# A change to a kernel

A Trainium2 kernel in raw Bass. Each change is traced through the code before it is run; then its result is given, and at the end why.

## The inputs

From the reference program:

~~~python
D_MODEL = 1024
BATCH = 1
SEQ = 256
DEPTH = 2
N_MIXERS = 2
EPS = 1e-6
GLA_HEADS = 4
GLA_DK = D_MODEL // 2 // GLA_HEADS
GLA_DV = D_MODEL // GLA_HEADS
GLA_GATE_RANK = 16
GLA_GATE_NORM = 16.0
GLA_CHUNK = 64
GLA_IN = 2 * GLA_HEADS * GLA_DK + 2 * GLA_HEADS * GLA_DV + GLA_GATE_RANK
MOBA_HEADS = 8
MOBA_HD = D_MODEL // MOBA_HEADS
MOBA_BLOCK = 256
MOBA_TOPK = 3
MOBA_QCHUNK = 64
MOBA_IN = 3 * MOBA_HEADS * MOBA_HD
ROPE_THETA = 10000.0
D_FF = 4 * D_MODEL
N_GLA_LAYERS = (DEPTH + 1) // 2
N_MOBA_LAYERS = DEPTH // 2
kernel_name = "hybrid_gla_moba_adaln_trunk"
_drawn_inputs = setup_inputs
def setup_inputs(seed: int = 0) -> dict:
    key = jax.random.key(seed)
    ks = jax.random.split(key, 20)
    D = D_MODEL
    nrm = lambda k, shape, fan_in: jax.random.normal(k, shape, jnp.float32) * (fan_in ** -0.5)
    x = jax.random.normal(ks[0], (BATCH, SEQ, D), jnp.float32)
    c = jax.random.normal(ks[1], (BATCH, D), jnp.float32)
    positions = jnp.broadcast_to(jnp.arange(SEQ, dtype=jnp.int32), (BATCH, SEQ))
    return {
        "x": x,
        "c": c,
        "positions": positions,
        "ada_w": nrm(ks[2], (DEPTH, D, 6 * D), D),
        "ada_b": 0.01 * jax.random.normal(ks[3], (DEPTH, 6 * D), jnp.float32),
        "norm_mix_g": 1.0 + 0.05 * jax.random.normal(ks[4], (DEPTH, D), jnp.float32),
        "norm_mlp_g": 1.0 + 0.05 * jax.random.normal(ks[5], (DEPTH, D), jnp.float32),
        "gla_w_in": nrm(ks[6], (N_GLA_LAYERS, D, GLA_IN), D),
        "gla_w_gate_up": nrm(ks[7], (N_GLA_LAYERS, GLA_GATE_RANK, GLA_HEADS * GLA_DK), GLA_GATE_RANK),
        "gla_b_gate": 0.01 * jax.random.normal(ks[8], (N_GLA_LAYERS, GLA_HEADS * GLA_DK), jnp.float32),
        "gla_onorm_g": 1.0 + 0.05 * jax.random.normal(ks[9], (N_GLA_LAYERS, GLA_DV), jnp.float32),
        "gla_w_out": nrm(ks[10], (N_GLA_LAYERS, GLA_HEADS * GLA_DV, D), GLA_HEADS * GLA_DV),
        "moba_w_in": nrm(ks[11], (N_MOBA_LAYERS, D, MOBA_IN), D),
        "moba_q_norm_g": 1.0 + 0.05 * jax.random.normal(ks[12], (N_MOBA_LAYERS, MOBA_HD), jnp.float32),
        "moba_k_norm_g": 1.0 + 0.05 * jax.random.normal(ks[13], (N_MOBA_LAYERS, MOBA_HD), jnp.float32),
        "moba_w_out": nrm(ks[14], (N_MOBA_LAYERS, MOBA_HEADS * MOBA_HD, D), MOBA_HEADS * MOBA_HD),
        "mlp_w1": nrm(ks[15], (DEPTH, D, D_FF), D),
        "mlp_w2": nrm(ks[16], (DEPTH, D_FF, D), D_FF),
    }
def setup_inputs(seed=0):
    import zlib
    import numpy as np
    out = dict(_drawn_inputs(seed))
    spreads = {}
    factors = {'gla_b_gate': 8.0, 'moba_q_norm_g': 8.0, 'moba_k_norm_g': 8.0}
    for name, (base, spread) in spreads.items():
        noise = np.random.default_rng([zlib.crc32(name.encode()), seed]).standard_normal(out[name].shape)
        drawn = base * np.exp(spread * noise) if base else spread * noise
        out[name] = __import__('jax').numpy.asarray(drawn.astype(out[name].dtype))
    for name, factor in factors.items():
        out[name] = (out[name] * factor).astype(out[name].dtype)
    return out
~~~

## The kernel

This version passes the check below. Parts that the changes do not touch are left out, as marked.

~~~python
from contextlib import ExitStack
import concourse.bass as bass
from concourse import mybir
F32 = mybir.dt.float32
F32R = mybir.dt.float32r
I32 = mybir.dt.int32
ALU = mybir.AluOpType
ACT = mybir.ActivationFunctionType
X_AXIS = mybir.AxisListType.X
P = 128
TB = 2
COLS = 512
RAW = 4
SPLIT = 4
UNIT = 1024
ADA_ACC = 8
L = 64
# ... lines 18 to 21 left out
def trunk_kernel(nc, x_d, c_d, pos_d, ada_w, ada_b, mix_g, mlp_g, gla_in, gla_up, gla_bg, gla_og,
                 gla_out, moba_in, moba_qg, moba_kg, moba_out, w1_d, w2_d, eye_d, keep_d, amask_d,
                 restart_d, invf_d, out_d):
    DEPTH, D = mix_g.shape
    KC = D // P
    SEQ = x_d.shape[1]
    RANK, HDK = gla_up.shape[1:]
    DV = gla_og.shape[1]
    GH = gla_out.shape[1] // DV
    DK = HDK // GH
    NCH = SEQ // L
    HD = moba_qg.shape[1]
    MH = D // HD
    NJ = w1_d.shape[2] // COLS
    HC = COLS // P
    assert (SEQ, D, DK, HD, DV) == (TB * P, 1024, P, P, 256) and D == 2 * COLS and 2 * GH == MH
    MIX_BLOCKS = 8
# ... lines 39 to 44 stand in the diff
    with ctx:
        def sb(name, shape, dt=F32):
            return ctx.enter_context(nc.sbuf_tensor(name, shape, dt))
        def sem(name):
            return ctx.enter_context(nc.semaphore(name))
        w_raw = sb("w_raw", [P, RAW, 2, UNIT])
        w_hi = sb("w_hi", [P, SPLIT, UNIT], F32R)
        w_lo = sb("w_lo", [P, SPLIT, UNIT], F32R)
        ada_raw = sb("ada_raw", [P, 2, KC // 2, COLS])
        ada_acc = sb("ada_acc", [P, ADA_ACC, COLS])
        x = sb("x", [P, TB, D])
        a_hi = sb("a_hi", [P, KC, SEQ], F32R)
        a_lo = sb("a_lo", [P, KC, SEQ], F32R)
        m_hi = sb("m_hi", [P, HC, SEQ], F32R)
        m_lo = sb("m_lo", [P, HC, SEQ], F32R)
        gates = sb("gates", [P, 2, D])
        eye = sb("eye", [P, P])
        keep = sb("keep", [P, P], I32)
# ... lines 63 to 68 stand in the diff
        eps = sb("eps", [P, 1])
        onorm = sb("onorm", [P, DV])
        amask = sb("amask", [P, 3 * P])
        glr_w = sb("glr_w", [P, KC, RANK])
        glr_up = sb("glr_up", [RANK, HDK])
        glrT = sb("glrT", [RANK, SEQ])
        dec = sb("dec", [P, GH, NCH])
        pos_i = sb("pos_i", [P, TB], I32)
# ... lines 77 to 110 left out
        restart = area(12 * K1, GH * NCH, L)
# ... lines 112 to 123 left out
        c_rows = area(2 * K1, P)[0:KC]
        ada_pre = [area((4 + 2 * i) * K1, KC // 2, COLS) for i in range(4)]
        ada_row = [area(13 * K1, 2, COLS)[0:97], area(10 * K1, 2, COLS)[0:97]]
        ps = ctx.enter_context(nc.psum_tensor("ps", [P, 8, COLS], F32))
        S_SS, S_LN, S_R0, S_V, S_B, S_RS = 0, 8, 16, 24, 32, 40
        S_O = 48
        S_B2 = (S_O, 160)
# ... lines 131 to 138 stand in the diff
        set_up = sem("set_up")
        ada_sw_in = [sem(f"ada_sw_in{i}") for i in range(2)]
        ada_pre_in = [sem(f"ada_pre_in{i}") for i in range(4)]
        ada_pe = sem("ada_pe")
        row_ok = sem("row_ok")
# ... lines 144 to 146 left out
        mod_T, mod_red, mod_ok = sem("mod_T"), sem("mod_red"), sem("mod_ok")
# ... lines 148 to 152 left out
        ahi_ok, a_ok = sem("ahi_ok"), sem("a_ok")
        in_out = sem("in_out")
# ... lines 155 to 171 left out
        C_MIX, C_MLP = 0, DEPTH * KC
        C_BG = C_MLP + DEPTH * KC
        C_AB = C_BG + GH
        N_ROWS = C_AB + DEPTH * 4 * KC
        N_VEC = 3 + 2 * DEPTH
        ADA_FIRST = ADA_PE[0]
# ... lines 178 to 182 left out
        def tile(tb):
            return slice(tb * P, (tb + 1) * P)
        def acc_slot(b):
            return (b + 4) % ADA_ACC
        def in_bank(n, tb):
            return 4 + 2 * (n % 2) + tb
# ... lines 189 to 195 left out
        def ada_part(b, half):
            l, n = b // 12, b % 12
            src = ada_w[l, half * 4 * P:(half + 1) * 4 * P, n * COLS:(n + 1) * COLS]
# ... lines 199 to 207 stand in the diff
                                    ).then_inc(ada_sw_in[half], 16)
            for l, first, end in ((0, 5, 12), (1, 0, 7)):
                with pool.Fori(first, end) as n:
# ... lines 211 to 213 left out
            with pool.Fori(7, 11) as n:
                for half in range(2):
                    pool.wait_ge(ada_pe, 2 * n - 2 * 7 + 8 + half + 1)
# ... lines 217 to 221 left out
        def _(sp):
            def load_ada(b, half):
                if b == 3:
                    sp.wait_ge(ada_pe, half + 1)
                sp.dma_start(ada_raw[:, half], ada_part(b, half)).then_inc(ada_in[half], 16)
            def load_pre(i, b):
                for half in range(2):
                    sp.dma_start(ada_pre[2 * i + half], ada_part(b, half)).then_inc(ada_pre_in[2 * i + half], 16)
            def load_piece(m, slot, src):
                if not (isinstance(m, int) and m < RAW):
                    sp.wait_ge(lo_made, 2 * (m - RAW) + 2)
                dst = w_raw[:, slot]
                if src.shape[1] == COLS:
                    dst = dst.rearrange("p u (k n) -> p (u k) n", k=2)
# ... lines 236 to 270 stand in the diff
                    sp.dma_start(pos_i[:, :], pos_d[0, :].rearrange("(b p) -> p b", p=P)).then_inc(tab_in, 16)
                sp.dma_start(r_w[:, 7, 0:HD // 2], invf_d.to_broadcast([P, HD // 2])).then_inc(tab_in, 16)
                sp.dma_start(r_w[:, 6, 0:HD], moba_qg.to_broadcast([P, HD])).then_inc(tab_in, 16)
# ... lines 274 to 293 stand in the diff
                base = mlp_base[l] // 2
                def w1(j, d, m, slot):
                    load_piece(m, slot, w1_d[l, 4 * d * P:4 * (d + 1) * P, bass.ds(j * COLS, COLS)])
                def w2(j, d, m, slot):
                    load_piece(m, slot, w2_d[l, bass.ds(j * COLS + 2 * d * P, 2 * P), :])
# ... lines 299 to 316 left out
            for tb in range(TB):
                sp.wait_ge(x_new, 2 * (2 * DEPTH - 1) + tb + 1)
                sp.dma_start(out_d[0, tb * P:(tb + 1) * P, :], x[:, tb]).then_inc(out_sem, 16)
            sp.wait_ge(out_sem, TB * 16)
        @block.tensor
        def _(pe):
            mm, tr = nc.tensor.matmul, nc.tensor.transpose
            def three(out, hi, lo, slot, wc, first, last):
                mm(out, hi, w_hi[:, slot, wc], start=first, stop=False)
                mm(out, hi, w_lo[:, slot, wc], start=False, stop=False)
                return mm(out, lo, w_hi[:, slot, wc], start=False, stop=last)
            def project(u0, banks, a_wait=None, side={}):
                for u in range(4):
                    pe.wait_ge(lo_made, u0 + u + 1)
                    if a_wait is not None:
                        pe.wait_ge(a_ok, a_wait + u + 1)
                    for k in range(2):
                        for tb in range(TB):
                            z = three(ps[:, banks[tb], :], a_hi[:, 2 * u + k, tile(tb)],
                                      a_lo[:, 2 * u + k, tile(tb)], u, slice(k * COLS, (k + 1) * COLS),
                                      u == 0 and k == 0, u == 3 and k == 1)
                    z.then_inc(unit_used, 1)
                    if u in side:
                        side[u]()
            def project_tiles(u0, banks, a_wait=None, side={}, y_done=False):
                for tb in range(TB):
                    for u in range(4):
                        if tb == 0:
                            pe.wait_ge(lo_made, u0 + u + 1)
                        if a_wait is not None:
                            pe.wait_ge(a_ok, a_wait + 4 * tb + u + 1)
# ... lines 348 to 350 left out
                        if tb == 1:
                            z.then_inc(unit_used, 1)
# ... lines 353 to 364 left out
            def ada_rows(b, half, bank):
                if b in (0, 3):
                    raw = ada_raw[:, half]
                    pe.wait_ge(ada_in[half], 16 if b == 0 else 32)
                elif b < 4:
                    raw = ada_pre[2 * (2 - b) + half]
                    pe.wait_ge(ada_pre_in[2 * (2 - b) + half], 16)
                else:
                    raw = ada_raw[:, half]
                    pe.wait_ge(ada_sw_in[half], 16 * (b - 3))
                for k in range(4):
                    z = mm(ps[32 * k:32 * k + 1, bank, :], c_act[:, 4 * half + k:4 * half + k + 1], raw[:, k],
                           start=half == 0, stop=half == 1)
                z.then_inc(ada_pe, 1)
            def ada_cols(i, bank, c0=0):
# ... lines 380 to 386 stand in the diff
                mm(ps[:, bank, :], ones[:, :], ada_acc[:, acc_slot(b)], start=True, stop=True).then_inc(gate_p, 1)
            def turn_norm(v, tb):
                pe.wait_ge(xn_ok, 2 * v + tb + 1)
                if v > 0 and tb == 1:
                    pe.wait_ge(a_ok, A_NORM[v] + 4)
                for k in range(KC):
                    bank, at = chunk_at(v, k)
                    z = tr(ps[:, bank, at + tb * P:at + (tb + 1) * P], xn[:, tb, k * P:(k + 1) * P], eye[:, :])
# ... lines 395 to 411 stand in the diff
                pe.wait_ge(in_out, 10 + 2 * pair)
                pe.wait_ge(ot_ok, pair + 1)
# ... lines 414 to 419 left out
            def out_project(l, side={}):
                v = 2 * l + 1
                def turn():
                    pe.wait_ge(a_ok, A_OUT[l] + 4)
                    pe.wait_ge(mod_red, 4 + v)
# ... lines 425 to 429 left out
            def mlp(l):
# ... lines 431 to 439 left out
                def up(u0, side={}, first=False):
                    for u in range(4):
                        pe.wait_ge(lo_made, u0 + u + 1)
# ... lines 443 to 451 left out
                        z.then_inc(unit_used, 1)
                        if u in side:
                            side[u]()
                def down(u0, j, first):
                    for u in range(4):
                        pe.wait_ge(lo_made, u0 + u + 1)
# ... lines 458 to 463 left out
                        z.then_inc(unit_used, 1)
# ... lines 465 to 478 left out
                for tb in range(TB if l + 1 < DEPTH else 1):
                    for u in range(4):
                        if tb == 0:
                            pe.wait_ge(lo_made, u0 + u + 1)
# ... lines 483 to 487 left out
                        if tb == 1:
                            z.then_inc(unit_used, 1)
# ... lines 490 to 493 left out
                        if l + 1 < DEPTH and (tb, u) == (1, 3):
                            pe.wait_ge(gate_ok, 4 * l + 4)
                            pe.wait_ge(mod_red, 4 + v + 1)
                            turn_norm(v + 1, 0)
                for h in range(2 if l + 1 == DEPTH else 0):
                    for u in range(4):
                        z = three(ps[:, y_bank(1, h, 1), :], m_hi[:, u, tile(1)], m_lo[:, u, tile(1)],
                                  u, slice(h * COLS, (h + 1) * COLS), False, u == 3)
                        if h == 1:
                            z.then_inc(unit_used, 1)
                    if h == 0:
                        z.then_inc(y_ok, 1)
            def gla():
                def glr():
                    pe.wait_ge(glr_in, 32)
# ... lines 509 to 511 left out
                def logits():
# ... lines 513 to 523 left out
                def turn_k():
                    pe.wait_ge(in_out, 2)
                    turn_tok(0, 2, kT_p)
                def turn_q():
                    pe.wait_ge(in_out, 4)
                    pe.wait_ge(z_ok, 1)
                    turn_tok(1, 0, qT_p)
                def turn_tail():
# ... lines 532 to 536 left out
                def scores():
# ... lines 538 to 543 left out
                def update(h):
                    if h == 0:
                        pe.wait_ge(att_ok, 1)
                        pe.wait_ge(kt_ok, 1)
                        pe.wait_ge(in_out, 6)
                    elif h >= 2:
                        pe.wait_ge(in_out, 8)
                        pe.wait_ge(st_ok, h - 1)
                    for c in range(NCH - 1):
                        q = slice(64 * (c % 2), 64 * (c % 2) + 64)
                        z = mm(ps[:, 2 * (h % 2) + c % 2, (c // 2) * DV:(c // 2 + 1) * DV],
                               k_tail[q, c // 2, h, :], g_v[q, c // 2, h * DV:(h + 1) * DV], start=True, stop=True)
                    z.then_inc(u_p, 1)
                def output(pair):
                    pe.wait_ge(st_ok, 3 + pair)
                    for tb in range(TB):
                        for h in (2 * pair, 2 * pair + 1):
                            o = ps[:, 2 * pair + tb, (h % 2) * DV:(h % 2 + 1) * DV]
                            z = mm(o, att[:, tb, h, :], g_v[:, tb, h * DV:(h + 1) * DV], start=True, stop=True)
                            for c in (2 * tb, 2 * tb + 1):
                                if c == 0:
                                    continue
                                q = slice(64 * (c % 2), 64 * (c % 2) + 64)
# ... lines 567 to 591 stand in the diff
                    fin_gate(4 + i, 2 + i)
            def moba():
                def gate1():
                    pe.wait_ge(a_ok, A_NORM[2] + 8)
                    for i in range(2):
# ... lines 597 to 603 stand in the diff
                def turn_rot(n):
                    pe.wait_ge(rot_ok, n + 1)
                    if n == 0:
# ... lines 607 to 614 left out
                def scores(h):
                    if h == 0:
                        pe.wait_ge(mod_red, 4 + 3)
# ... lines 618 to 638 left out
                sides = [{}, {0: gate1}] + [{3: (lambda n=n: turn_rot(n))} for n in range(4)]
# ... lines 640 to 643 left out
                for n in range(6):
                    if n >= 2:
                        pe.wait_ge(in_out, 12 + 2 * (n - 1))
# ... lines 647 to 654 left out
                for i in range(MH + LAG_V):
# ... lines 656 to 661 left out
                    if i == LAG_V:
                        pe.wait_ge(in_out, 24)
# ... lines 664 to 666 left out
            tr(ps[:, 4, 0:KC], c_rows[:, :], eye[0:KC, 0:KC]).then_inc(c_T, 1)
# ... lines 668 to 677 left out
        def _(act):
            A = nc.scalar.activation
            steps = [0]
            def link(ins):
                steps[0] += 1
                ins.then_inc(act_step, 1)
                act.wait_ge(act_step, steps[0])
            def hi(u, c, round_):
                if c % 2 == 0:
                    act.wait_ge(raw_in[c // 2], 16 * round_ + 16)
                if not (isinstance(u, int) and u < SPLIT):
                    act.wait_ge(unit_used, u - SPLIT + 1)
                A(w_hi[:, c % SPLIT], w_raw[:, c // 2, c % 2], ACT.Copy).then_inc(hi_made, 1)
            def hi_at(u):
# ... lines 692 to 699 stand in the diff
                A(xn[:, tb], x[:, tb], ACT.Square, accum_out=stat[:, S_SS + i:S_SS + i + 1]).then_inc(ss_ok, 1)
                act.wait_ge(ss_ok, i + 1)
                A(stat[:, S_LN + i:S_LN + i + 1], stat[:, S_SS + i:S_SS + i + 1], ACT.Ln, scale=1.0 / D,
                  bias=eps[:, :]).then_inc(ln_ok, 1)
                act.wait_ge(ln_ok, i + 1)
                A(stat[:, S_R0 + i:S_R0 + i + 1], stat[:, S_LN + i:S_LN + i + 1], ACT.Exp, scale=-0.5
                  ).then_inc(r0_ok, 1)
            def modulate(v, ts, i0, quarters=range(4)):
                l, s = v // 2, v % 2
                for q in quarters:
# ... lines 710 to 712 left out
                    bank, at = chunk_at(v, k)
                    A(hT[:, k, ts], ps[:, bank, at + ts.start:at + ts.stop], ACT.Identity,
                      scale=modc[:, l, 2 * s + 1, k:k + 1], bias=modc[:, l, 2 * s, k:k + 1]).then_inc(hA_ok, 1)
                    act.wait_ge(hA_ok, i0 + q + 1)
                    act.wait_ge(hD_ok, i0 + q + 1)
                    A(a_hi[:, k:k + 2, ts], hT[:, k:k + 2, ts], ACT.Copy).then_inc(ahi_ok, 1)
            def ada_out(i):
# ... lines 720 to 726 stand in the diff
                act.wait_ge(mod_ok, 2 + v)
                for q in quarters:
                    act.wait_ge(xT_ok, i0 + 2 * (q // 2) + 2)
                    for k in (2 * q, 2 * q + 1):
                        bank, at = chunk_at(v, k)
                        z = A(hT[:, k, ts], ps[:, bank, at + ts.start:at + ts.stop], ACT.Identity,
                              scale=modc[:, l, 2 * s + 1, k:k + 1], bias=modc[:, l, 2 * s, k:k + 1])
                    z.then_inc(hA_ok, 1)
# ... lines 735 to 751 stand in the diff
                squares(v, 0)
                for u in range(3):
                    hi_at(u0 + u)
# ... lines 755 to 759 left out
            def o_hi(l):
                for q in range(4):
# ... lines 762 to 768 stand in the diff
                def glr():
                    act.wait_ge(glr_p, 1)
                    A(glrT[:, :], ps[0:RANK, 0, 0:SEQ], ACT.Copy).then_inc(glr_ok, 1)
                def softplus():
                    act.wait_ge(z_ok, 1)
                    link(A(g_t, g_t, ACT.Exp))
                    A(g_t, g_t, ACT.Ln, bias=1.0).then_inc(ez_ok, 1)
                def decays():
                    act.wait_ge(G_ok, 1)
                    A(g_i, g_s, ACT.Exp, scale=-1.0 / 16).then_inc(eG_ok, 1)
                    A(g_t, g_t, ACT.Exp, scale=1.0 / 16).then_inc(eG_ok, 1)
                    A(g_e, g_s, ACT.Exp, scale=1.0 / 16).then_inc(eG_ok, 1)
# ... lines 781 to 793 left out
                def o_root():
                    act.wait_ge(oss_ok, 8)
                    link(A(stat[:, S_O + 8:S_O + 16], stat[:, S_O:S_O + 8], ACT.Ln, scale=1.0 / DV, bias=eps[:, :]))
                    A(stat[:, S_O + 16:S_O + 24], stat[:, S_O + 8:S_O + 16], ACT.Exp, scale=-0.5).then_inc(or0_ok, 1)
# ... lines 798 to 800 left out
                    nc.scalar.preload_act_table_set(SETS_LN_EXP)
                def k_in():
# ... lines 803 to 810 stand in the diff
                    (4, 3): [lambda: read_in(0, 3, [g_v[:, tb, COLS:D] for tb in range(TB)])],
                    (5, 2): [lambda: o_squares(0)],
                    (5, 3): [lambda: o_squares(1), o_root],
                    (6, 0): [silu_set,
                             lambda: read_in(0, 4, [silu_r[:, tb, 0:COLS] for tb in range(TB)], ACT.Silu)],
                    (6, 2): [lambda: read_in(0, 5, [silu_r[:, tb, COLS:D] for tb in range(TB)], ACT.Silu)],
# ... lines 817 to 824 left out
            def moba():
                def stats(n):
# ... lines 827 to 833 left out
                    act.wait_ge(in_out, 12 + 2 * n + 2)
# ... lines 835 to 842 left out
                    A(stat[:, st + 16:st + 24], stat[:, st + 8:st + 16], ACT.Exp, scale=-0.5).then_inc(br0_ok, 1)
# ... lines 844 to 872 left out
                def read_pT(h):
# ... lines 874 to 876 left out
                    A(b_pT[:, h % 4], ps[:, 2 + h % 2, 0:3 * P], ACT.Copy).then_inc(pT_ok, 1)
# ... lines 878 to 886 left out
            def mlp(l):
                base, m0 = mlp_base[l], l * NJ
                def relus():
                    act.wait_ge(unit_used, base + 4)
                    for tb in range(TB):
                        A(relu[:, tb], ps[:, tb, :], ACT.Relu).then_inc(relu_ok, 1)
                def squares_of(j, b, src):
                    if not (isinstance(j, int) and m0 + j == 0):
                        act.wait_ge(m_ok, 2 * (m0 + j) - 1 + b)
                    A(sq[:, 2 * b:2 * b + 2], src, ACT.Square).then_inc(sq_ok, 1)
# ... lines 897 to 900 left out
                def hidden(j, u_done):
                    act.wait_ge(unit_used, u_done)
                    act.wait_ge(sq_ok, 2 * (m0 + j))
                    for b in range(2):
                        A(relu_c[:, 2 * b:2 * b + 2], ps[:, 2 * b:2 * b + 2, 0:SEQ], ACT.Relu).then_inc(relu_ok, 1)
# ... lines 906 to 927 left out
            def sines():
# ... lines 929 to 931 left out
                A(r_w[:, 4:6, 0:n], r_w[:, 2:4, 0:n], ACT.Sin).then_inc(sc_ok, 1)
# ... lines 933 to 935 left out
            A(c_act[:, :], ps[:, 4, 0:KC], ACT.Silu).then_inc(c_ok, 1)
            nc.scalar.preload_act_table_set(SETS_LN_EXP)
            act.wait_ge(set_up, 2)
# ... lines 939 to 949 left out
        def _(dve):
            V = nc.vector
            steps = [0]
            def link(ins):
                steps[0] += 1
                ins.then_inc(dve_step, 1)
                dve.wait_ge(dve_step, steps[0])
            def lo(u, c):
                dve.wait_ge(hi_made, u + 1)
                V.tensor_tensor(w_lo[:, c % SPLIT], w_raw[:, c // 2, c % 2], w_hi[:, c % SPLIT].bitcast(F32),
                                ALU.subtract).then_inc(lo_made, 1)
# ... lines 961 to 975 left out
            def first_mods(i, b, bank):
                vec, h = b // 2, slice(4 * (b % 2), 4 * (b % 2) + 4)
                m = modc[:, 0, vec, h]
                dve.wait_ge(col_T, i + 1)
                at = C_AB + vec * KC + h.start
                V.tensor_tensor(m, ps[:, bank, 0:4], cols[:, at:at + 4], ALU.add).then_inc(mod_red, 1)
                if vec == 1:
                    dve.wait_ge(mod_red, i + 1)
                    g = C_MIX + h.start
                    V.scalar_tensor_tensor(m, m, 1.0, cols[:, g:g + 4], op0=ALU.add, op1=ALU.mult
                                           ).then_inc(mod_ok, 1)
            def mods(v, bank):
# ... lines 988 to 992 left out
                at = C_AB + (4 * l + 2 * s) * KC
                V.tensor_tensor(modc[:, l, 2 * s:2 * s + 2].rearrange("p a k -> p (a k)"), ps[:, bank, 0:2 * KC],
                                cols[:, at:at + 2 * KC], ALU.add).then_inc(mod_red, 1)
                dve.wait_ge(mod_red, 4 + v)
                g = (C_MLP if s else C_MIX) + l * KC
                m = modc[:, l, 2 * s + 1]
# ... lines 999 to 1005 stand in the diff
            def newton(r, v, b, r0):
                link(V.tensor_tensor(b, v, r0, ALU.mult))
                link(V.tensor_tensor(b, b, r0, ALU.mult))
                link(V.tensor_scalar(b, b, -0.5, 1.5, ALU.mult, ALU.add))
                link(V.tensor_tensor(r, r0, b, ALU.mult))
# ... lines 1011 to 1019 left out
            def modulate(v, ts, i0, a0, quarters=range(4), after=None):
                l, s = v // 2, v % 2
                dve.wait_ge(mod_ok, 2 + v if v else 1 + quarters[0] // 2)
                def odd(q):
                    k = 2 * q + 1
                    bank, at = chunk_at(v, k)
                    dve.wait_ge(xT_ok, i0 + 2 * (q // 2) + 2)
                    V.tensor_scalar(hT[:, k, ts], ps[:, bank, at + ts.start:at + ts.stop],
# ... lines 1028 to 1030 left out
                for q in quarters:
                    if q + 1 in quarters:
                        odd(q + 1)
                    a_low(a0 + q, q, hT[:, 2 * q:2 * q + 2, ts], ts)
# ... lines 1035 to 1041 stand in the diff
                V.tensor_copy(cols[:, 0:N_ROWS], ps[:, 5, 0:N_ROWS]).then_inc(vec_ok, 1)
                dve.wait_ge(vec_ok, 1)
                for i in range(2):
                    first_mods(i, ADA_FIRST[i], 4 + i)
                modulate(0, slice(0, SEQ), 0, 0, range(2), lo_at)
# ... lines 1047 to 1053 stand in the diff
                V.memset(ps[:, 0, :], 0.0).then_inc(set_up, 1)
            def norm(v):
                l, s = v // 2, v % 2
                u0 = (mix_base, mlp_base)[s][l]
# ... lines 1058 to 1061 left out
                dve.wait_ge(unit_used, u0)
# ... lines 1063 to 1074 left out
            def a_low(i, q, src, ts):
                dve.wait_ge(ahi_ok, i + 1)
                V.tensor_tensor(a_lo[:, 2 * q:2 * q + 2, ts], src, a_hi[:, 2 * q:2 * q + 2, ts].bitcast(F32),
                                ALU.subtract).then_inc(a_ok, 1)
# ... lines 1079 to 1088 left out
            def out_project(l):
# ... lines 1090 to 1093 left out
                dve.wait_ge(unit_used, mix_base[l] + 28)
# ... lines 1095 to 1099 left out
            def gla():
                def logits():
# ... lines 1102 to 1107 left out
                def cumulate():
                    dve.wait_ge(ez_ok, 1)
                    dve.wait_ge(con_in, 64)
# ... lines 1111 to 1115 left out
                    V.tensor_tensor(g_t.rearrange("p h (c i) -> p (h c) i", i=L),
                                    G[:, :, L - 1:L].to_broadcast([P, GH * NCH, L]), G, ALU.subtract).then_inc(G_ok, 1)
                def keys():
# ... lines 1119 to 1125 left out
                def queries():
# ... lines 1127 to 1134 left out
                def zero():
# ... lines 1136 to 1157 left out
                def normed(pair):
                    r = stat[:, S_O + 40:S_O + 48]
                    for tb in range(TB):
                        for h in (2 * pair, 2 * pair + 1):
                            z = V.scalar_tensor_tensor(o_tok[:, tb, h * DV:(h + 1) * DV],
                                                       ps[:, 2 * pair + tb, (h % 2) * DV:(h % 2 + 1) * DV],
                                                       r[:, 4 * tb + h:4 * tb + h + 1], onorm[:, :],
                                                       op0=ALU.mult, op1=ALU.mult)
                    z.then_inc(on_ok, 1)
                def gated(pair):
                    cs = slice(pair * COLS, (pair + 1) * COLS)
                    dve.wait_ge(in_out, 10 + 2 * pair)
                    dve.wait_ge(on_ok, pair + 1)
                    for tb in range(TB):
# ... lines 1172 to 1184 stand in the diff
                        lo_at(mix_base[0] + 4 * n + u)
                        for t in tasks.get((n, u), []):
                            t()
# ... lines 1188 to 1196 left out
            def moba():
                def cosines(n):
# ... lines 1199 to 1201 left out
                    dve.wait_ge(in_out, 12 + 2 * n + 2)
                    t = tab[:, 1 - n % 2, 0].rearrange("p (a d) -> p a d", a=TB)
                    for tb in range(TB):
                        V.tensor_tensor(b_t[:, tb].rearrange("p (h d) -> p h d", h=4),
                                        b_tok[n % 2][:, tb].rearrange("p (h d) -> p h d", h=4),
                                        t[:, tb:tb + 1].to_broadcast([P, 4, HD]), ALU.mult).then_inc(dve_step, 1)
                        steps[0] += 1
                def rotate(n):
                    t = tab[:, 1 - n % 2, 1].rearrange("p (a s d) -> p a s d", a=TB, s=2)
                    for tb in range(TB):
                        src = b_tok[n % 2][:, tb].rearrange("p (h s d) -> p h s d", h=4, s=2)
# ... lines 1213 to 1219 left out
                def scale(n):
# ... lines 1221 to 1227 left out
                    V.tensor_tensor(b_r.rearrange("p a (h d) -> p (a h) d", h=4),
                                    b_t.rearrange("p a (h d) -> p (a h) d", h=4),
                                    r[:, :, None].to_broadcast([P, 8, HD]), ALU.mult).then_inc(rot_ok, 1)
# ... lines 1231 to 1267 left out
            def mlp(l):
                base, m0 = mlp_base[l], l * NJ
                def hidden(j, used, first=False):
                    for b in range(2):
                        dve.wait_ge(sq_ok, 2 * (m0 + j) + b + 1)
                        if b == 0 and not first:
                            dve.wait_ge(unit_used, used)
# ... lines 1275 to 1317 left out
                else:
                    dve.wait_ge(y_ok, 2 * l + 3)
                    residual(1, 1, 0, 1, False)
                    dve.wait_ge(unit_used, base + 8 * NJ)
                    residual(1, 1, 1, 1, True)
            def angles(again):
                H2 = HD // 2
                W = TB * H2
                ang, n, r = r_w[:, 0, 0:W], r_w[:, 4:6, 0:W], r_w[:, 2:4, 0:W]
                if not again:
                    dve.wait_ge(tab_in, 64)
# ... lines 1329 to 1337 left out
                    src = r_w[:, 0:1, 0:W].to_broadcast([P, 2, W])
                else:
                    link(V.tensor_scalar(n, r, 1.0 / (2.0 * 3.141592653589793), None, ALU.mult))
                    src = r
                link(V.tensor_scalar(n, n, MAGIC, None, ALU.add))
                link(V.tensor_scalar(n, n, -MAGIC, None, ALU.add))
                for part in TWO_PI:
                    link(V.scalar_tensor_tensor(r, n, -part, src, op0=ALU.mult, op1=ALU.add))
                    src = r
# ... lines 1347 to 1350 left out
            def tables():
# ... lines 1352 to 1360 left out
                            z = V.scalar_tensor_tensor(o[:, 1, tb, s], sin, 1.0 if s else -1.0,
                                                       gain[:, (1 - s) * H2:(2 - s) * H2], op0=ALU.mult, op1=ALU.mult)
# ... lines 1363 to 1368 stand in the diff
                if l == 0:
                    gla()
# ... lines 1371 to 1387 left out
    after = i[:, None] <= i[None, :]
# ... lines 1389 to 1403 left out
    for n, (shape, dtype) in enumerate(_OUTS):
# ... lines 1405 to 1410 left out
~~~

## The check

Each version is built for the chip and then run in the instruction-level simulator with its race detector on. The run must end, and the outputs must be finite and agree with the reference within bounds. A version can fail by a data race, a semaphore race, a deadlock, NaN or inf, wrong values, a read of memory that it has not written, or a refusal by the build. The simulator fills memory that was never written with NaN and refuses most reads of bytes that still belong to an earlier tile. The race detector takes semaphore waits and drains, with what follows from them, as order. Queue order serves between TensorE's matmuls and transposes, except in the row-tile case below; on another engine it does not order a compute instruction's write after an earlier compute instruction's read, whatever the distance. It also counts as data races, when nothing orders them, two engines on one PSUM bank and 32-partition quadrant, reads included; two matmuls from different row tiles of one tiling mode into one bank and quadrant; and two Pool instructions in which different Q7 cores both read or both write the same 16 partitions, the cores being counted from each operand's start partition. A wait on an engine's compute instruction covers its earlier compute instructions. Most reads of SBUF or PSUM bytes last written under another tensor's name are refused, padding included.

## Change 1, to the kernel above

~~~diff
--- before.py
+++ after.py
@@ -39,6 +39,8 @@
     mix_base = [l * 4 * (MIX_BLOCKS + 2 * NJ) for l in range(DEPTH)]
     mlp_base = [b + 4 * MIX_BLOCKS for b in mix_base]
     MIX_IN = [[1, 0, 2, 3, 4, 5], [2, 0, 3, 1, 4, 5]]
+    FIRST = [(0, 0), (0, 1), (1, 0), (1, 1), (0, 2), (0, 3), (1, 2), (1, 3)]
+    FIRST_DONE = [6, 8]
     mix_w = [(gla_in[0], gla_out[0]), (moba_in[0], moba_out[0])]
     ADA_PE = [[0, 2, 1, 3], [18, 19, 20, 21]]
     ctx = ExitStack()
@@ -63,6 +65,7 @@
         ones = sb("ones", [P, P])
         rows = sb("rows", [P, P])
         cols = sb("cols", [P, P])
+        sel = sb("sel", [P, 1])
         c_act = sb("c_act", [P, KC])
         modc = sb("modc", [P, DEPTH, 4, KC])
         stat = sb("stat", [P, 192])
@@ -131,8 +134,10 @@
         S_MX = 112
         raw_in = [sem(f"raw_in{i}") for i in range(RAW)]
         ada_in = [sem(f"ada_in{i}") for i in range(2)]
-        vec_in, x_in, glr_in, out_sem = sem("vec_in"), sem("x_in"), sem("glr_in"), sem("out_sem")
-        tab_in, con_in, gb_in = sem("tab_in"), sem("con_in"), sem("gb_in")
+        vec_in, glr_in, out_sem = sem("vec_in"), sem("glr_in"), sem("out_sem")
+        x_in = [sem(f"x_in{i}") for i in range(TB)]
+        tab_in, con_in = sem("tab_in"), sem("con_in")
+        gb_in = [sem(f"gb_in{i}") for i in range(DEPTH)]
         hi_made, lo_made = sem("hi_made"), sem("lo_made")
         unit_used = sem("unit_used")
         ada_mac = sem("ada_mac")
@@ -199,9 +204,32 @@
             return src.rearrange("(k p) n -> p k n", p=P)
         @block.gpsimd
         def _(pool):
+            def vec(at, n, src):
+                nc.gpsimd.dma_start(rows[at:at + n, :], src).then_inc(vec_in, 16)
+            vec(C_MIX, DEPTH * KC, mix_g.rearrange("l (k p) -> (l k) p", p=P))
+            vec(C_MLP, DEPTH * KC, mlp_g.rearrange("l (k p) -> (l k) p", p=P))
+            vec(C_BG, GH, gla_bg[0, :].rearrange("(k p) -> k p", p=P))
+            for l in range(DEPTH):
+                for s in range(2):
+                    vec(C_AB + (2 * l + s) * 2 * KC, 2 * KC,
+                        ada_b[l, 3 * s * D:(3 * s + 2) * D].rearrange("(k p) -> k p", p=P))
+            pool.wait_ge(ada_pe, 4)
+            with nc.allow_non_contiguous_dma(reason="sixteen columns"):
+                nc.gpsimd.dma_start(glr_w[:, :, :],
+                                    gla_in[0, :, gla_in.shape[2] - RANK:].rearrange("(k p) n -> p k n", p=P)
+                                    ).then_inc(glr_in, 16)
+            nc.gpsimd.dma_start(glr_up[:, :], gla_up[0]).then_inc(glr_in, 16)
             for half in range(2):
                 pool.wait_ge(ada_pe, 6 + half + 1)
                 nc.gpsimd.dma_start(ada_raw[:, half], ada_part(4, half)).then_inc(ada_sw_in[half], 16)
+            nc.gpsimd.dma_start(restart.rearrange("p a b -> p (a b)"), restart_d.to_broadcast([P, GH * SEQ])
+                                ).then_inc(con_in, 16)
+            nc.gpsimd.dma_start(keep[:, :], keep_d).then_inc(con_in, 16)
+            nc.gpsimd.dma_start(onorm[:, :], gla_og.to_broadcast([P, DV])).then_inc(con_in, 16)
+            nc.gpsimd.dma_start(amask[:, :], amask_d).then_inc(con_in, 16)
+            for s in range(2):
+                nc.gpsimd.dma_start(gates[:, s], ada_b[0:1, (3 * s + 2) * D:(3 * s + 3) * D].to_broadcast([P, D])
+                                    ).then_inc(gb_in[0], 16)
             def load(l, n, half):
                 src = ada_w[l, half * 4 * P:(half + 1) * 4 * P, bass.ds(n * COLS, COLS)]
                 nc.gpsimd.dma_start(ada_raw[:, half], src.rearrange("(k p) n -> p k n", p=P)
@@ -236,35 +264,15 @@
                 sp.dma_start(dst, src.rearrange("(k p) n -> p k n", p=P)).then_inc(raw_in[slot], 16)
             sp.dma_start(c_rows[:, :], c_d[0, :].rearrange("(k p) -> k p", p=P)).then_inc(c_in, 16)
             sp.dma_start(eye[:, :], eye_d).then_inc(c_in, 16)
+            for tb in range(TB):
+                sp.dma_start(x[:, tb], x_d[0, tb * P:(tb + 1) * P, :]).then_inc(x_in[tb], 16)
             for half in range(2):
                 load_ada(0, half)
-            for tb in range(TB):
-                sp.dma_start(x[:, tb], x_d[0, tb * P:(tb + 1) * P, :]).then_inc(x_in, 16)
-            def vec(at, n, src):
-                sp.dma_start(rows[at:at + n, :], src).then_inc(vec_in, 16)
-            vec(C_MIX, DEPTH * KC, mix_g.rearrange("l (k p) -> (l k) p", p=P))
-            vec(C_MLP, DEPTH * KC, mlp_g.rearrange("l (k p) -> (l k) p", p=P))
-            vec(C_BG, GH, gla_bg[0, :].rearrange("(k p) -> k p", p=P))
-            for l in range(DEPTH):
-                for s in range(2):
-                    vec(C_AB + (2 * l + s) * 2 * KC, 2 * KC,
-                        ada_b[l, 3 * s * D:(3 * s + 2) * D].rearrange("(k p) -> k p", p=P))
-            def constants():
-                with nc.allow_non_contiguous_dma(reason="sixteen columns"):
-                    sp.dma_start(glr_w[:, :, :],
-                                 gla_in[0, :, gla_in.shape[2] - RANK:].rearrange("(k p) n -> p k n", p=P)
-                                 ).then_inc(glr_in, 16)
-                sp.dma_start(glr_up[:, :], gla_up[0]).then_inc(glr_in, 16)
-                sp.dma_start(keep[:, :], keep_d).then_inc(con_in, 16)
-                sp.dma_start(amask[:, :], amask_d).then_inc(con_in, 16)
-                sp.dma_start(onorm[:, :], gla_og.to_broadcast([P, DV])).then_inc(con_in, 16)
-                sp.dma_start(restart.rearrange("p a b -> p (a b)"), restart_d.to_broadcast([P, GH * SEQ])
-                             ).then_inc(con_in, 16)
-                gate_biases(0)
+            load_pre(0, 2)
             def gate_biases(l):
                 for s in range(2):
                     sp.dma_start(gates[:, s], ada_b[l:l + 1, (3 * s + 2) * D:(3 * s + 3) * D].to_broadcast([P, D])
-                                 ).then_inc(gb_in, 16)
+                                 ).then_inc(gb_in[l], 16)
             def rotary_in():
                 sp.wait_ge(x_new, 2)
                 with nc.allow_non_contiguous_dma(reason="256 numbers"):
@@ -274,20 +282,19 @@
                 sp.dma_start(r_w[:, 6, HD:2 * HD], moba_kg.to_broadcast([P, HD])).then_inc(tab_in, 16)
             def mixer(l):
                 w_in, w_out = mix_w[l]
-                for n in range(MIX_BLOCKS):
+                order = [(n, d) for n in range(MIX_BLOCKS) for d in range(2)]
+                if l == 0:
+                    order[1:3] = [(1, 0), (0, 1)]
+                for i, (n, d) in enumerate(order):
                     w, c0 = (w_in, MIX_IN[l][n] * COLS) if n < 6 else (w_out, (n - 6) * COLS)
-                    if l == 0 and n == 0:
-                        load_pre(0, 2)
-                    for d in range(2):
-                        m = mix_base[l] // 2 + 2 * n + d
-                        load_piece(m, m % RAW, w[4 * d * P:4 * (d + 1) * P, c0:c0 + COLS])
-                        if l == 0 and n == 0 and d == 0:
-                            load_pre(1, 1)
-                            for half in range(2):
-                                load_ada(3, half)
-                    if l == 0 and n == 0:
-                        constants()
-                    if l == 1 and n == 1:
+                    m = mix_base[l] // 2 + i
+                    load_piece(m, m % RAW, w[4 * d * P:4 * (d + 1) * P, c0:c0 + COLS])
+                    if l == 0 and i == 0:
+                        load_pre(1, 1)
+                    if l == 0 and i == 1:
+                        for half in range(2):
+                            load_ada(3, half)
+                    if l == 1 and (n, d) == (1, 1):
                         sp.wait_ge(x_new, 4)
                         gate_biases(1)
             def mlp(l):
@@ -380,7 +387,7 @@
                 pe.wait_ge(row_ok, i + 1)
                 for q in range(4):
                     z = mm(ps[:, bank, c0 + q:c0 + q + 1], ada_row[i // 4][:, i % 2, q * P:(q + 1) * P],
-                           ones[0:97, 0:1], start=True, stop=True)
+                           sel[0:97, :], start=True, stop=True)
                 z.then_inc(col_T, 1)
             def fin_gate(b, bank):
                 pe.wait_ge(ada_mac, 8 * (ada_turn(b) + 1))
@@ -395,17 +402,17 @@
                     if (v > 0 or tb == TB - 1) and k % 4 >= 2:
                         z.then_inc(xT_ok, 1)
             def first_norm():
+                for tb in range(TB):
+                    turn_norm(0, tb)
                 pe.wait_ge(c_ok, 1)
-                pe.wait_ge(set_up, 2)
+                pe.wait_ge(set_up, 3)
                 for half in range(2):
                     ada_rows(0, half, 6)
                 pe.wait_ge(vec_in, 16 * N_VEC)
                 tr(ps[:, 5, 0:N_ROWS], rows[0:N_ROWS, :], eye[0:N_ROWS, 0:N_ROWS]).then_inc(vec_T, 1)
+                ada_rows(2, 0, 7)
                 ada_cols(0, 4)
-                for tb in range(TB):
-                    turn_norm(0, tb)
-                for half in range(2):
-                    ada_rows(2, half, 7)
+                ada_rows(2, 1, 7)
                 pe.wait_ge(vec_ok, 1)
                 ada_cols(1, 5)
             def turn_o(pair):
@@ -567,25 +574,38 @@
                                 z = mm(o[q], q_dec[:, h, c * L:(c + 1) * L], state[c][:, h, :],
                                        start=False, stop=True, skip_group_check=True)
                     z.then_inc(o_p, 1)
-                def second_mods():
+                def second_rows(i):
+                    for half in range(2):
+                        ada_rows(ADA_FIRST[i], half, i - 2)
+                def second_cols():
                     for i in range(2, 4):
-                        for half in range(2):
-                            ada_rows(ADA_FIRST[i], half, 4 + i)
-                    for i in range(2, 4):
-                        ada_cols(i, 4 + i)
-                sides = [{1: second_mods, 3: glr},
-                         {0: logits, 2: turn_k},
-                         {1: turn_q, 2: turn_tail, 3: scores},
-                         {2: lambda: update(0), 3: lambda: update(1)},
+                        ada_cols(i, i - 2)
+                def first_blocks(sides):
+                    for s, (n, u) in enumerate(FIRST):
+                        pe.wait_ge(lo_made, mix_base[0] + s + 1)
+                        if n == 0:
+                            pe.wait_ge(a_ok, u + 1)
+                        if (n, u) == (0, 2):
+                            pe.wait_ge(mod_red, 4)
+                        for k in range(2):
+                            for tb in range(TB):
+                                z = three(ps[:, in_bank(n, tb), :], a_hi[:, 2 * u + k, tile(tb)],
+                                          a_lo[:, 2 * u + k, tile(tb)], s % SPLIT, slice(k * COLS, (k + 1) * COLS),
+                                          u == 0 and k == 0, u == 3 and k == 1)
+                        z.then_inc(unit_used, 1)
+                        if s in sides:
+                            sides[s]()
+                sides = [None, None,
+                         {0: turn_k, 1: turn_q, 3: turn_tail},
+                         {0: scores, 2: lambda: update(0), 3: lambda: update(1)},
                          {0: lambda: update(2), 1: lambda: update(3), 2: lambda: output(0), 3: lambda: output(1)},
                          {}]
                 pe.wait_ge(mod_red, 2)
-                for n in range(6):
-                    if n == 1:
-                        pe.wait_ge(mod_red, 4)
-                    if n >= 2:
-                        pe.wait_ge(in_out, 2 * (n - 1))
-                    project(mix_base[0] + 4 * n, (in_bank(n, 0), in_bank(n, 1)), 0 if n == 0 else None, sides[n])
+                first_blocks({1: lambda: second_rows(2), 3: lambda: (second_rows(3), second_cols()),
+                              5: glr, 6: logits})
+                for n in range(2, 6):
+                    pe.wait_ge(in_out, 2 * (n - 1))
+                    project(mix_base[0] + 4 * n, (in_bank(n, 0), in_bank(n, 1)), None, sides[n])
                 turn_o(0)
                 pe.wait_ge(on_ok, 2)
                 for i in range(2):
@@ -597,7 +617,7 @@
                         fin_gate(16 + i, 2 + i)
                 def rows(i, half):
                     if i == 0:
-                        pe.wait_ge(set_up, 3)
+                        pe.wait_ge(set_up, 4)
                     elif half == 0:
                         ada_cols(3 + i, 1, 4 * (i - 1))
                     ada_rows(18 + i, half, 0)
@@ -692,8 +712,7 @@
                 hi(u, u % 8, u // 8)
             def squares(v, tb):
                 if v == 0:
-                    if tb == 0:
-                        act.wait_ge(x_in, 32)
+                    act.wait_ge(x_in[tb], 16)
                 else:
                     act.wait_ge(x_new, 2 * (v - 1) + tb + 1)
                 i = 2 * v + tb
@@ -720,7 +739,7 @@
                 act.wait_ge(ada_pe, 2 * i + 2)
                 if i >= 2:
                     act.wait_ge(col_T, i - 1)
-                A(ada_row[i // 4][:, i % 2], ps[0:97, 6 + i % 2 if i < 4 else 0, :], ACT.Copy).then_inc(row_ok, 1)
+                A(ada_row[i // 4][:, i % 2], ps[0:97, (6, 7, 0, 1, 0)[min(i, 4)], :], ACT.Copy).then_inc(row_ok, 1)
             def modulate_tile(v, tb, quarters):
                 l, s = v // 2, v % 2
                 i0, ts = N_PAIRS[v] + 4 * tb, tile(tb)
@@ -735,17 +754,17 @@
                     act.wait_ge(hA_ok, i0 + q + 1)
                     A(a_hi[:, 2 * q:2 * q + 2, ts], hT[:, 2 * q:2 * q + 2, ts], ACT.Copy).then_inc(ahi_ok, 1)
             def first_norm():
-                ada_out(0)
                 for tb in range(TB):
                     squares(0, tb)
-                ada_out(1)
+                for i in range(2):
+                    ada_out(i)
                 for u in range(2):
                     hi_at(u)
                 modulate(0, slice(0, SEQ), 0, range(2))
-                ada_out(2)
                 for u in range(2, 4):
                     hi_at(u)
-                ada_out(3)
+                for i in range(2, 4):
+                    ada_out(i)
                 modulate(0, slice(0, SEQ), 0, range(2, 4))
             def norm(v):
                 u0 = (mix_base, mlp_base)[v % 2][v // 2]
@@ -762,7 +781,7 @@
                     act.wait_ge(oT_ok, 4 * l + q + 1)
                     A(a_hi[:, 2 * q:2 * q + 2], ps[:, 4 + q, :], ACT.Copy).then_inc(ahi_ok, 1)
             def read_in(l, n, dst, func=ACT.Copy):
-                act.wait_ge(unit_used, mix_base[l] + 4 * n + 4)
+                act.wait_ge(unit_used, FIRST_DONE[n] if l == 0 and n < 2 else mix_base[l] + 4 * n + 4)
                 for tb in range(TB):
                     A(dst[tb], ps[:, in_bank(n, tb), :], func).then_inc(in_out, 1)
             def gla():
@@ -803,8 +822,8 @@
                     read_in(0, 0, [g_tok[:, 0, tb] for tb in range(TB)])
                     glr()
                 tasks = {
-                    (1, 3): [k_in],
-                    (2, 0): [softplus],
+                    (2, 1): [k_in],
+                    (2, 2): [softplus],
                     (2, 3): [lambda: read_in(0, 1, [g_tok[:, 1, tb] for tb in range(TB)]), decays],
                     (3, 2): [tail],
                     (3, 3): [lambda: read_in(0, 2, [g_v[:, tb, 0:COLS] for tb in range(TB)])],
@@ -999,7 +1018,7 @@
                 V.scalar_tensor_tensor(m, m, 1.0, cols[:, g:g + KC], op0=ALU.add, op1=ALU.mult
                                        ).then_inc(mod_ok, 1)
             def gate(i, bank):
-                dve.wait_ge(gb_in, 32 * (i // 4 + 1))
+                dve.wait_ge(gb_in[i // 4], 32)
                 dve.wait_ge(gate_p, i + 1)
                 g = gates[:, (i % 4) // 2, (i % 2) * COLS:(i % 2 + 1) * COLS]
                 V.tensor_tensor(g, ps[:, bank, :], g, ALU.add).then_inc(gate_ok, 1)
@@ -1035,7 +1054,6 @@
                     if after is not None:
                         after(q)
             def first_norm():
-                dve.wait_ge(x_in, 32)
                 for tb in range(TB):
                     scaled(0, tb)
                 dve.wait_ge(vec_T, 1)
@@ -1047,7 +1065,7 @@
                 for u in range(2, 4):
                     lo_at(u)
                 for i in range(2, 4):
-                    first_mods(i, ADA_FIRST[i], 4 + i)
+                    first_mods(i, ADA_FIRST[i], i - 2)
                 modulate(0, slice(0, SEQ), 0, 0, range(2, 4))
             def zero_rows():
                 dve.wait_ge(a_ok, A_NORM[2] + 8)
@@ -1172,13 +1190,13 @@
                         z = V.tensor_tensor(o_tok[:, tb, cs], o_tok[:, tb, cs], silu_r[:, tb, cs], ALU.mult)
                     z.then_inc(ot_ok, 1)
                 tasks = {
-                    (2, 0): [logits], (2, 1): [cumulate], (2, 3): [keys], (3, 1): [queries, zero],
+                    (2, 1): [logits], (2, 2): [cumulate], (2, 3): [keys], (3, 1): [queries, zero],
                     (3, 3): [masked], (4, 1): [lambda: states(0)], (4, 2): [lambda: states(1)],
                     (5, 0): [lambda: states(2)], (5, 1): [lambda: states(3)],
                     (5, 3): [o_scales, lambda: normed(0)],
                     (6, 0): [lambda: normed(1), lambda: gated(0)],
                 }
-                slots = [(1, 0), (1, 2), (2, 0), (3, 1), (3, 2), (3, 3), (4, 0), (4, 2), (5, 0), (5, 2)]
+                slots = [(1, 3), (2, 0), (3, 0), (3, 1), (3, 2), (3, 3), (4, 0), (4, 2), (5, 0), (5, 2)]
                 adas = {at: (4 + i // 2, i % 2) for i, at in enumerate(slots)}
                 for n in range(1, 7):
                     for u in range(4):
@@ -1363,6 +1381,10 @@
                 z.then_inc(tab_ok, 1)
             V.memset(eps[:, :], EPS)
             V.memset(ones[:, :], 1.0).then_inc(set_up, 1)
+            link(V.memset(sel[:, :], 0.0))
+            for k in range(4):
+                z = V.memset(sel[32 * k:32 * k + 1, :], 1.0)
+            z.then_inc(set_up, 1)
             V.memset(ps[:, 6:8, :], 0.0).then_inc(set_up, 1)
             first_norm()
             for l in range(DEPTH):
~~~

### Trace

1. Hunks in order.
- `FIRST`, `FIRST_DONE`: unit order of input blocks 0 and 1.
- `sel` [P,1]; `x_in` and `gb_in` become lists.
- Pool: takes the `vec`, `glr`, `con_in` and layer-0 `gb_in` DMAs, after `ada_pe` 4 or 8 for some.
- SP: x first, `load_pre(0, 2)` early, `order[1:3]` swapped, `load_ada(3)` at i==1.
- `ada_cols`: rhs `sel[0:97, :]`.
- PE `first_norm`: turns first, `set_up` 3. New `second_rows`, `second_cols` (banks 0, 1), `first_blocks`, moved sides; `rows` waits `set_up` 4.
- ACT: `x_in[tb]`, bank table in `ada_out`, order of `first_norm`, `read_in`, tasks.
- DVE: `gb_in[i // 4]`, lost `x_in` wait, `first_mods` banks, tasks and slots, `sel` memsets.

2. `set_up`. DVE increments run: `ones` 1, `sel` 2, `ps[:, 6:8]` 3, `zero_rows` 4. PE waits 3 before `ada_rows(0, half, 6)` and 4 before the later rows. ACT still waits 2, and needs `eps`, whose memset precedes the `ones` increment. ACT reads banks 6 and 7 only after `ada_pe`, whose matmuls follow `set_up` 3. No wait went stale.

3. `sel`. The zero memset goes through `link`, so it finishes before the four one-row memsets at partitions 0, 32, 64, 96. Those are disjoint, and the last increments `set_up`. PE's wait on 3 covers them. The operand is fp32, K=97, N=1, the shape of `ones[0:97, 0:1]`.

4. Is 0 times stale data a NaN? `ada_out(2)` copies `ps[0:97, 0, :]`; `ada_rows` writes only rows 0, 32, 64, 96 of it, and bank 0 had no memset. Block banks are 4 to 7 and `first_norm` writes 4 to 7 elsewhere, so the turned x lies in 0 to 3, two 256-column chunks a bank, all 128 partitions. The rows not written therefore hold finite x values, as `first_mm` clears bits and not data, which the Trainium skill states on its PSUM page. The values times `sel`'s zeros vanish. `chunk_at` is left out, so which chunks fill banks 0 and 1 is not printed.

5. Are banks 0 and 1 free at `second_rows(2)`, the side after s=1? The turns increment `xT_ok` at k=2, 3, 6, 7, and ACT takes even k and DVE odd k; this fits k 0 to 3 in two banks and k 4 to 7 in two others. At s=1 PE has waited `a_ok` 2. `a_low` follows `ahi_ok`, and ACT issues that after `hA_ok` and `hD_ok` of the same quarter. So both engines have read k 0 to 3. If those are banks 0 and 1, the rows write after the reads. DVE does not start `odd(2)` in those banks.

6. Inside that region. `ada_rows(1)` goes to bank 0, `ada_pe` 5 and 6; `ada_out(2)` waits 6 and `col_T` 1. `ada_rows(3)` goes to bank 1, `ada_pe` 7 and 8; `ada_out(3)` waits 8 and `col_T` 2. `ada_cols(2, 0)` waits `row_ok` 3, after ACT's read of bank 0; `ada_cols(3, 1)` waits `row_ok` 4. `first_mods` reads banks 0 and 1 after `col_T` 3 and 4. At s=4 PE waits `mod_red` 4, so `glr` in bank 0 at s=5 comes after DVE's read. Table index: i=0..3 gives 6, 7, 0, 1; i=7 gives `min(7, 4)`, bank 0. Closed.

7. `first_norm`. The counts are `ada_rows(0)` 1, 2 and `ada_rows(2)` 3, 4, and ACT waits 2 and 4. Between the halves of bank 7 only `ada_cols(0, 4)` intervenes, in bank 4, so no bits of bank 7 are cleared. `ada_cols(0)` waits `row_ok` 1, which is later on ACT than the read of bank 4 for `c_act`. Bank 5: `vec_ok` precedes `ada_cols(1, 5)`. At s=2 block 1 writes banks 6 and 7; `row_ok` 2 was waited in `ada_cols(1)`. Blocks 4 and 5 start after `mod_red` 2. No collision.

8. Does DVE now read x unordered? The body of `scaled` is left out. Its scale is built from `S_R0`, which ACT signals by `r0_ok`; that Exp follows `ss_ok` and ACT's wait on `x_in[tb]`. A wait there carries the load. The missing line is only presumed.

9. Weights. Pieces load as (0,0), (1,0), (0,1), (1,1), two units each: units (0,0), (0,1), (1,0), (1,1), (0,2), (0,3), (1,2), (1,3), which is `FIRST`. Slots are s%4, and s=4 reuses slot 0 after `unit_used` 1 in `hi`. Block 0 ends with 6 units, block 1 with 8: `FIRST_DONE`. Units (1,2), (1,3) come after `a_ok` 4 at s=5.

10. DMAs. `vec_in` has 3+4=7 increments, equal to `N_VEC`. `con_in` totals 64, `glr_in` 32; `gb_in[0]` has 32 from Pool, `gb_in[1]` 32 from SP after `x_new` 4. All waits shown on `vec_in`, `con_in`, `glr_in` and `gb_in` are on full totals, so order of completion among their DMAs is immaterial. `restart` lies at 12*K1 for 1024 numbers, beside `ada_row[0]` at 13*K1; it was formerly loaded earlier and had to survive to `cumulate`. Pool's `ada_raw` overwrite waits `ada_pe` 7 and 8, after b=3 is read. SP's overwrite for b=3 waits 1 and 2.

11. Deadlock at the start? SP at i==1 waits `ada_pe` 1 and 2, needing c, x and ada pieces already issued. Pieces 2 and 3 serve units 4 to 7 only. ACT makes hi 2, 3 before `ada_out(2)`; DVE makes lo 2, 3 before `first_mods(2)`. PE s=3 needs `lo_made` 4, then `row_ok` 4. Units 4 onward come after both `first_norm` bodies. No cycle.

12. Later sides. `logits` after unit 6 presumably needs ACT's `glr` at (2,1): hi 9 needs `unit_used` 6, `read_in` needs 6, and `glr_p` came at s=5. DVE `logits` at (2,1), ACT `softplus` at (2,2) with hi 10 needing 7, DVE `cumulate` at (2,2) follow. `turn_q` after unit 9 waits `in_out` 4, from ACT (2,3), hi 11 needing 8. `turn_tail` after unit 11 may wait DVE's `keys` at (2,3), hi 11 needing 8: PE has given 12. `scores` after unit 12 may wait `queries` at (3,1), needing 10. `update(0)` after unit 14 waits `in_out` 6, from (3,3), hi 15 needing 12. DVE's first ada at (1,3) needs `ada_pe` 7, already given at s=3. All close; inner waits of `scores` and `turn_tail` are left out.

13. Weighing. The riskiest access is ACT's copy of `ps[0:97, 0, :]` with stale rows; full-bank transposes make it finite, `sel` removes it, and PE's `a_ok` wait at s=1 orders the overwrite. The open parts are `chunk_at` and `scaled`, and both fit the printed waits. The forecast is that the version passes.

Verdict before the run: it passes the check (chance of passing: 82 in 100).

### Result

The version passed the check. It also gave the right result on a Trainium2 chip.

## Why change 1 passed

A near version failed with a semaphore race:

~~~text
SemaphoreRace: Activation (I-2733) waits for semaphore $107 x_in >= 16, which can be met by SP (I-159) (incremented it to 16) and also by SP (I-160) (incremented it to 32): on hardware the wait may pass after either.
~~~

From that version to this one:

~~~diff
--- before.py
+++ after.py
@@ -135,6 +135,8 @@
         raw_in = [sem(f"raw_in{i}") for i in range(RAW)]
         ada_in = [sem(f"ada_in{i}") for i in range(2)]
-        vec_in, x_in, glr_in, out_sem = sem("vec_in"), sem("x_in"), sem("glr_in"), sem("out_sem")
-        tab_in, con_in, gb_in = sem("tab_in"), sem("con_in"), sem("gb_in")
+        vec_in, glr_in, out_sem = sem("vec_in"), sem("glr_in"), sem("out_sem")
+        x_in = [sem(f"x_in{i}") for i in range(TB)]
+        tab_in, con_in = sem("tab_in"), sem("con_in")
+        gb_in = [sem(f"gb_in{i}") for i in range(DEPTH)]
         hi_made, lo_made = sem("hi_made"), sem("lo_made")
         unit_used = sem("unit_used")
@@ -228,5 +230,5 @@
             for s in range(2):
                 nc.gpsimd.dma_start(gates[:, s], ada_b[0:1, (3 * s + 2) * D:(3 * s + 3) * D].to_broadcast([P, D])
-                                    ).then_inc(gb_in, 16)
+                                    ).then_inc(gb_in[0], 16)
             def load(l, n, half):
                 src = ada_w[l, half * 4 * P:(half + 1) * 4 * P, bass.ds(n * COLS, COLS)]
@@ -264,5 +266,5 @@
             sp.dma_start(eye[:, :], eye_d).then_inc(c_in, 16)
             for tb in range(TB):
-                sp.dma_start(x[:, tb], x_d[0, tb * P:(tb + 1) * P, :]).then_inc(x_in, 16)
+                sp.dma_start(x[:, tb], x_d[0, tb * P:(tb + 1) * P, :]).then_inc(x_in[tb], 16)
             for half in range(2):
                 load_ada(0, half)
@@ -271,5 +273,5 @@
                 for s in range(2):
                     sp.dma_start(gates[:, s], ada_b[l:l + 1, (3 * s + 2) * D:(3 * s + 3) * D].to_broadcast([P, D])
-                                 ).then_inc(gb_in, 16)
+                                 ).then_inc(gb_in[l], 16)
             def rotary_in():
                 sp.wait_ge(x_new, 2)
@@ -711,5 +713,5 @@
             def squares(v, tb):
                 if v == 0:
-                    act.wait_ge(x_in, 16 * tb + 16)
+                    act.wait_ge(x_in[tb], 16)
                 else:
                     act.wait_ge(x_new, 2 * (v - 1) + tb + 1)
@@ -1017,5 +1019,5 @@
                                        ).then_inc(mod_ok, 1)
             def gate(i, bank):
-                dve.wait_ge(gb_in, 32 * (i // 4 + 1))
+                dve.wait_ge(gb_in[i // 4], 32)
                 dve.wait_ge(gate_p, i + 1)
                 g = gates[:, (i % 4) // 2, (i % 2) * COLS:(i % 2 + 1) * COLS]
~~~

The load of x was most easily broken. The kernel before the change waited once on ACT, `act.wait_ge(x_in, 32)`, the total of both DMAs, so either order of landing was safe. The change lets ACT square tile 0 before tile 1 has landed, and DVE drops its own wait. With one semaphore, as in the near version, `act.wait_ge(x_in, 16 * tb + 16)` at tb 0 asks for 16, which either DMA's increments can meet. The message names this: Activation I-2733 waits for x_in >= 16, and SP I-159 and I-160 can both meet it. The passing version has `.then_inc(x_in[tb], 16)` and `act.wait_ge(x_in[tb], 16)`, so each count belongs to one load.

The deciding rule stands in the message, and the Trainium skill's DMA page agrees: completion is not FIFO per issuing engine, and in-flight DMAs sharing a semaphore can fill an intermediate count. No chip run of the near version is given.

The other new risk is the stale rows of banks 0 and 1 under `ps[0:97, ...]`: finite transposed x that `sel` multiplies by zero, with rows 0, 32, 64 and 96 overwritten only after `a_ok` 2. That rests partly on `chunk_at`, which is left out.

The trace in hindsight. The forecast was right. Step 8 came nearest to the decisive place: it rests x on "ACT's wait on `x_in[tb]`", but never tests why 16 per tile needs its own semaphore. Step 10 gives the rule, full totals, for some other DMAs: 7 increments in `vec_in`, 64 in `con_in`, 32 in `glr_in`, and 32 in each of `gb_in[0]` and `gb_in[1]`, all correct on recount.

Step 7 misnames what it means in "Blocks 4 and 5 start after `mod_red` 2": its point concerns banks 4 and 5, which hold block 0.

Steps 4 and 5 rested on the unseen `chunk_at`, step 8 on the body of `scaled`, step 12 on inner waits left out. The pass settles those doubts for the simulator, and the correct chip result shows no harm there.

To carry over. When a wait for the total of several DMAs is split into one wait per tile, check that each tile's DMA has its own semaphore, or that the increments of each later DMA are ordered after the earlier wait or after the increments which that wait counts, since a partial count on a shared one can otherwise be met by any of the loads.
